# A change to a kernel

A Trainium2 kernel in Tile. Each change is traced through the code before it is run; then its result is given, and at the end why.

## The inputs

From the reference program:

~~~python
D_MODEL = 1024
BATCH = 1
SEQ = 512
DEPTH = 1
HEAD_DIM = 64
D_MIX = D_MODEL
NSA_WIDTH = D_MIX // 2
NSA_HEADS = NSA_WIDTH // HEAD_DIM
NSA_KV_HEADS = 2
NSA_GQA = NSA_HEADS // NSA_KV_HEADS
KV_WIDTH = NSA_KV_HEADS * HEAD_DIM
CMP_BLOCK = 32
CMP_STRIDE = 16
CMP_HIDDEN = 2 * HEAD_DIM
SEL_BLOCK = 64
SEL_TOPK = 16
WINDOW = 512
Q_BLOCK = 64
N_BRANCH = 3
RWKV_WIDTH = D_MIX - NSA_WIDTH
RWKV_HEADS = RWKV_WIDTH // HEAD_DIM
DECAY_LORA = 64
AAA_LORA = 64
GATE_LORA = 128
D_FF = 4 * D_MODEL
RMS_EPS = 1e-6
GN_EPS = HEAD_DIM * 1e-5
NEG_BIG = -1e30
FORCED_SCORE = 1e6
NSA_SIZES = (NSA_WIDTH,) + (KV_WIDTH,) * 6 + (NSA_HEADS * N_BRANCH,)
RWKV_SIZES = (RWKV_WIDTH,) * 3 + (DECAY_LORA, AAA_LORA, GATE_LORA)
NSA_COLS = sum(NSA_SIZES)
RWKV_COLS = sum(RWKV_SIZES)
D_IN_PROJ = NSA_COLS + RWKV_COLS
kernel_name = 'hybrid_nsa_rwkv7_layer'
_first_inputs = setup_inputs
_narrow_inputs = setup_inputs
~~~

The reference program's inputs, by name, type and shape:

~~~text
x: float32 [1, 512, 1024]
ln_mix_g: float32 [1, 1024]
w_in: float32 [1, 1024, 3096]
nsa_gate_b: float32 [1, 24]
q_norm_g: float32 [1, 64]
kc_norm_g: float32 [1, 64]
ks_norm_g: float32 [1, 64]
kw_norm_g: float32 [1, 64]
cmp_k_pos: float32 [1, 32, 64]
cmp_k_w1: float32 [1, 2048, 128]
cmp_k_w2: float32 [1, 128, 64]
cmp_v_pos: float32 [1, 32, 64]
cmp_v_w1: float32 [1, 2048, 128]
cmp_v_w2: float32 [1, 128, 64]
rwkv_mu: float32 [1, 1792]
rwkv_w0: float32 [1, 512]
rwkv_w2: float32 [1, 64, 512]
rwkv_a0: float32 [1, 512]
rwkv_a2: float32 [1, 64, 512]
rwkv_g2: float32 [1, 128, 512]
rwkv_k_k: float32 [1, 512]
rwkv_k_a: float32 [1, 512]
rwkv_r_k: float32 [1, 8, 64]
rwkv_lnx_w: float32 [1, 512]
rwkv_lnx_b: float32 [1, 512]
w_out: float32 [1, 1024, 1024]
ln_ffn_g: float32 [1, 1024]
w_ff1: float32 [1, 1024, 4096]
w_ff2: float32 [1, 4096, 1024]
~~~

## The kernel

This version passes the check below. Parts that the changes do not touch are left out, as marked.

~~~python
import math
from contextlib import ExitStack
import numpy as np
import concourse.bass as bass
import concourse.tile as tile
from concourse import mybir
from concourse._compat import with_exitstack
F32 = mybir.dt.float32
F32R = mybir.dt.float32r
I32 = mybir.dt.int32
AF = mybir.ActivationFunctionType
ALU = mybir.AluOpType
AX = mybir.AxisListType
T = 512
URGENT = (1, 2)
PIN_AT = -1
D = 1024
NT = 4
KD = 8
NSA = 1304
RW0 = 1304
DFF = 4096
DECAY = math.exp(-0.5)
BIG = 1e33
PLACES = {
    'wr': (2144, 2), 'wh': (2144, 3), 'wl': (2144, 3), 'n8': (8192, 4), 'c': (2048, 6),
    'zk': (2048, 4), 'zr': (2048, 4), 'zv': (2048, 4), 'e': (2080, 5),
    'ar': (2048, 4), 'uv': (2048, 4), 'ga': (2048, 2), 'yl': (2048, 4), 'qu': (2048, 1), 'lv': (2048, 1),
    'bk': (6144, 1), 'inv': (1024, 6), 'x1': (1024, 1), 'sn': (1024, 2), 'yy': (2048, 2), 'o': (2048, 1),
    'kt': (2048, 8), 'vh': (2048, 4), 'qq': (2048, 7), 'tb': (2048, 1), 'cs': (1024, 3), 'pcm': (512, 4),
}
C_ID = 0
C_GM = 128
C_TRI = 256
C_LM = 384
C_EYE = 544
C_IND = 576
C_BS = 578
C_HM = 1090
C_N1 = 1092
C_DIST = 0
C_CD = 512
C_CV = 640
C_SLQ = 641
C_SLM = 649
C_N2 = 657
def make_consts():
# ... lines 48 to 70 left out
    for e in range(2):
        for sl in range(2):
            m = (p[:, None] // 64 == e) & (p[None] // 64 == sl)
            c[:, C_BS + 128 * (2 * e + sl):C_BS + 128 * (2 * e + sl) + 128] = m
    c2[:, C_SLQ:C_SLQ + 8] = 2.0 ** np.arange(1, 9)
    c2[:, C_SLM:C_SLM + 8] = 2.0 ** -np.arange(1, 9)
    return np.concatenate([c, c2], axis=1)
@with_exitstack
def layer(ctx: ExitStack, tc: tile.TileContext, A, cst, out, dbg=None):
    nc = tc.nc
    PSUM = bass.MemoryType.PSUM
    V, S, G, PE = nc.vector, nc.scalar, nc.gpsimd, nc.tensor
    def dump(name, ap):
        if dbg and name in dbg:
            nc.sync.dma_start(dbg[name], ap)
    def bc(ap, shape):
        return ap.to_broadcast(shape)
    clock = [0.0]
    done = {}
    urgent = []
    PEE = mybir.EngineType.PE
    def pin(first, k0):
        new = [i_ for i_ in nc.cur_bb.bb.instructions[k0:] if i_.engine == PEE]
        if not new:
            return
        if first:
            urgent[:] = [new[PIN_AT if PIN_AT < 0 else min(PIN_AT, len(new) - 1)]]
        elif urgent:
            for i_ in new:
                tc.add_manual_dep(i_, urgent[0].name,
                                  mybir.DependencyInfo(mybir.DependencyClass.NoSync, mybir.DependencyReason.DATA),
                                  reason="order")
    def merge(streams):
        live = [[pr, n, g_, clock[0], None] for n, (pr, g_) in enumerate(streams)]
        while live:
            for s_ in live:
                if s_[4] is not None and s_[4]():
                    s_[4] = None
                    s_[3] = max(s_[3], clock[0])
            can = [s_ for s_ in live if s_[4] is None]
            assert can, [s_[0] for s_ in live]
            ready = [s_ for s_ in can if s_[3] <= clock[0]]
            if not ready:
                clock[0] = min(s_[3] for s_ in can)
                continue
            s_ = min(ready, key=lambda z: (z[0], z[1]))
            k0 = len(nc.cur_bb.bb.instructions)
            try:
                r_ = next(s_[2])
            except StopIteration:
                r_ = None
            pin(s_[0] in URGENT, k0)
            if r_ is None:
                live.remove(s_)
                continue
            if callable(r_):
                s_[4] = r_
            else:
                clock[0] += r_[0]
                s_[3] = clock[0] + r_[1]
    cp = ctx.enter_context(tc.tile_pool(name="cp", bufs=1))
    sm = ctx.enter_context(tc.tile_pool(name="sm", bufs=2))
    up = ctx.enter_context(tc.tile_pool(name="up", bufs=1))
    psA = ctx.enter_context(tc.tile_pool(name="psA", bufs=1, space=PSUM))
    def bank(tag, n):
        return lambda shape, name, dt=F32: psA.tile(shape, dt, name=name, tag=tag, bufs=n)
    ps, pq_, pz_, pa_, pb_ = bank("ps", 2), bank("pq", 1), bank("pz", 1), bank("pa", 2), bank("pb", 2)
    def at(place, shape, name, dt=F32):
        size, n = PLACES[place]
        assert int(np.prod(shape[1:])) * 4 <= size
        return up.tile(shape, dt, name=name, tag=place, bufs=n)
    def cycle(*places):
        k = [0]
        def f(shape, name, dt=F32):
            k[0] += 1
            return at(places[(k[0] - 1) % len(places)], shape, name, dt)
        return f
    def small(n, name):
        return sm.tile([128, n], F32, name=name, tag=name)
    X = [[at('kt', [128, 512], "x") for _ in range(2)] for _ in range(NT)]
    def load_x(i):
        for b in range(2):
            nc.sync.dma_start(X[i][b], A['x'][0, i * 128:(i + 1) * 128, b * 512:(b + 1) * 512])
    for i in range(NT):
        load_x(i)
    CT = cp.tile([128, C_N1], F32, name="CT")
    nc.scalar.dma_start(CT, cst[:, 0:C_N1])
    ident = CT[:, C_ID:C_ID + 128]
    GM = CT[:, C_GM:C_GM + 128]
    TRI = CT[:, C_TRI:C_TRI + 128]
    IND = CT[:, C_IND:C_IND + 2]
    def gain_load(src, place):
        g_ = [at(place[b], [128, 512], "gain") for b in range(2)]
        for b in range(2):
            nc.scalar.dma_start(g_[b], src[0:1, b * 512:(b + 1) * 512].partition_broadcast(128))
        return g_
    g1 = gain_load(A['ln_mix_g'], ('vh', 'vh'))
    NV = 70
    vrow = at('vh', [NV, 128], "vrow")
    o = 0
    VO = {}
    def vload(key, src, rows):
        nonlocal o
        VO[key] = o
        nc.scalar.dma_start(vrow[o:o + rows, :], src)
        o += rows
    def vload_perm(key, src):
        nonlocal o
        VO[key] = o
        for p in range(2):
            nc.scalar.dma_start(
                vrow[o + 2 * p:o + 2 * p + 2, :].rearrange("e (f d) -> e f d", f=2),
                src[p * 256:(p + 1) * 256].rearrange("(f e d) -> e f d", f=2, e=2))
        o += 4
# ... lines 185 to 188 left out
    for key, nm in (('kk', 'rwkv_k_k'), ('ka', 'rwkv_k_a')):
        vload(key, A[nm][0].rearrange("(k p) -> k p", p=128), 4)
    vload('rk', A['rwkv_r_k'][0].rearrange("(f e) d -> f (e d)", e=2), 4)
    vload_perm('lnw', A['rwkv_lnx_w'][0])
    vload_perm('lnb', A['rwkv_lnx_b'][0])
    vload('pk', A['cmp_k_pos'][0].rearrange("(a e) d -> a (e d)", e=2), 16)
    vload('pv', A['cmp_v_pos'][0].rearrange("(a e) d -> a (e d)", e=2), 16)
    nv = o
    pvec = ps([128, nv], "pvec")
    PE.transpose(pvec, vrow[0:nv, :], ident[0:nv, 0:nv])
    VEC = cp.tile([128, nv], F32, name="VEC")
    V.tensor_copy(VEC, pvec)
    def vec(key, j=0, n=1):
        return VEC[:, VO[key] + j:VO[key] + j + n]
    OMU = cp.tile([128, 14], F32, name="OMU")
    V.tensor_scalar(OMU, vec('mu', 0, 14), -1.0, 1.0, op0=ALU.mult, op1=ALU.add)
    KAH = cp.tile([128, 4], F32, name="KAH")
    V.tensor_scalar(KAH, vec('ka', 0, 4), 0.5, None, op0=ALU.mult)
    KAC = cp.tile([128, 4], F32, name="KAC")
    V.tensor_scalar(KAC, vec('ka', 0, 4), -0.5, 1.0, op0=ALU.mult, op1=ALU.add)
    def rsqrt(v, n, key, p=128):
        y = small(n, "rs_y" + key)[0:p]
        t = small(n, "rs_t" + key)[0:p]
        V.tensor_scalar(y.bitcast(I32), v.bitcast(I32), 1, None, op0=ALU.logical_shift_right)
        V.tensor_scalar(y.bitcast(I32), y.bitcast(I32), -1, 0x5f3759df, op0=ALU.mult, op1=ALU.add)
        for _ in range(3):
            V.scalar_tensor_tensor(t, y, -0.5, y, op0=ALU.mult, op1=ALU.mult)
            V.tensor_tensor(t, t, v, op=ALU.mult)
            V.scalar_tensor_tensor(y, t, 1.5, y, op0=ALU.add, op1=ALU.mult)
        return y
    w_raw, w_hi, w_lo = cycle('wr'), cycle('wh'), cycle('wl')
    def split(raw, shape, hi=None, lo=None):
        hi = (hi or w_hi)(shape, "whi", F32R)
        lo = (lo or w_lo)(shape, "wlo", F32R)
        S.copy(hi, raw)
        V.tensor_tensor(lo, raw, hi.bitcast(F32), op=ALU.subtract)
        return hi, lo
    def wload(src, a, b, perm=False, hi=None, lo=None):
        raw = w_raw([128, a, b], "wraw")
        nc.sync.dma_start(raw, src)
        if not perm:
            return split(raw, [128, a, b], hi, lo)
        hi = w_hi([128, a, b], "whi", F32R)
        lo = w_lo([128, a, b], "wlo", F32R)
        for k in range(a):
            r_ = raw[:, k].rearrange("p (f e d) -> p e f d", f=2, e=2)
            h_ = hi[:, k].rearrange("p (e f d) -> p e f d", f=2, e=2)
            S.copy(h_, r_)
            V.tensor_tensor(lo[:, k].rearrange("p (e f d) -> p e f d", f=2, e=2), r_, h_.bitcast(F32),
                            op=ALU.subtract)
        return hi, lo
    def mm3(o_, l, r, first, last):
        PE.matmul(o_, l[0], r[0], start=first, stop=False)
        PE.matmul(o_, l[0], r[1], start=False, stop=False)
        PE.matmul(o_, l[1], r[0], start=False, stop=last)
    def norm_T(i, x_, gain, NH_, NL_, place, pool):
# ... lines 245 to 252 left out
        for b in range(2):
            V.scalar_tensor_tensor(tmp[b], x_[b], rs, gain[b], op0=ALU.mult, op1=ALU.mult)
            pt = pool([128, 4, 128], "pt")
            for kk in range(4):
                PE.transpose(pt[:, kk, :], tmp[b][:, kk * 128:(kk + 1) * 128], ident)
            S.copy(NH_[b][:, i], pt)
            V.tensor_tensor(NL_[b][:, i], pt, NH_[b][:, i].bitcast(F32), op=ALU.subtract)
    XH = [at('n8', [128, NT, 4, 128], "XH", F32R) for _ in range(2)]
    XL = [at('n8', [128, NT, 4, 128], "XL", F32R) for _ in range(2)]
    for i in range(NT):
        norm_T(i, X[i], g1, XH, XL, 'qq', pa_)
    def xk(k, i0=0, i1=NT):
        return XH[k // 4][:, i0:i1, k % 4, :], XL[k // 4][:, i0:i1, k % 4, :]
    def xt(k, i):
        return XH[k // 4][:, i, k % 4, :], XL[k // 4][:, i, k % 4, :]
    w_in = A['w_in'][0].rearrange("(k p) n -> p k n", p=128)
    t4 = lambda ap: ap.rearrange("p (i t) -> p i t", t=128)
    SG = at('c', [128, T], "SG")
    THA = at('c', [128, T], "THA")
    XA = at('c', [128, T], "XA")
# ... lines 273 to 275 left out
    SEL = THA[96:104, :].rearrange("p (a b) -> p a b", b=64)
    RST = XA[96:104, :].rearrange("p (i t) -> p i t", i=NT)
# ... lines 278 to 281 left out
    for p in range(2):
        for e in range(2):
            nc.scalar.dma_start(
                G2P[:, 2 * p + e, :].rearrange("r (f d) -> r f d", f=2),
                A['rwkv_g2'][0][:, p * 256:(p + 1) * 256].rearrange("r (f e d) -> r e f d", f=2, e=2)[:, e])
    G.tensor_copy(SEL, bc(ident[96:104, 96:104].unsqueeze(2), [8, 8, 64]))
    Z = {}
    sh_at = cycle('yy', 'yy', 'o')
    def shift_mix(pa, m, outs):
        tmp = sh_at([128, T], "sh")
        G.memset(tmp[:, 0:1], 0.0)
        S.activation(tmp[:, 1:T], pa[:, 0:T - 1], AF.Copy, scale=vec('mu', m))
        n = T // len(outs)
        for i, o_ in enumerate(outs):
            V.scalar_tensor_tensor(o_, pa[:, i * n:(i + 1) * n], OMU[:, m:m + 1], tmp[:, i * n:(i + 1) * n],
                                   op0=ALU.mult, op1=ALU.add)
    BLOCKS = [(RW0 + 6 * 256, 256, False), (RW0 + 512, 256, False), (RW0 + 768, 256, False), (RW0, 256, False),
              (RW0 + 256, 256, False), (RW0 + 1024, 256, True), (RW0 + 1280, 256, True), (512, 256, False),
              (768, 268, False), (1036, 268, False), (0, 256, False), (256, 256, False)]
    PIECES = [(c0, n, perm, h) for c0, n, perm in BLOCKS for h in range(4)]
# ... lines 302 to 304 left out
    def piece(c0, h):
        while len(ahead) < 3 and pos_[0] < len(PIECES):
            c_, n, perm, h_ = PIECES[pos_[0]]
            first = pos_[0] < 4
            ahead.append((c_, h_, wload(w_in[:, 2 * h_:2 * h_ + 2, c_:c_ + n], 2, n, perm,
                                        cycle('zv') if first else None, cycle('zr') if first else None)))
            pos_[0] += 1
        c_, h_, w_ = ahead.pop(0)
        assert (c_, h_) == (c0, h)
        return w_
    def feat_cols(c0, use, halves=False):
        turn[0] ^= 1
        pas = [(pa_, pb_)[turn[0]]([128, T], "pa") for _ in range(2)]
        W = []
        for a in range(2 if halves else 1):
            i0, i1 = (2 * a, 2 * a + 2) if halves else (0, NT)
            for h in range(4):
                if a == 0:
                    W.append(piece(c0, h))
                hi, lo = W[h]
                for kk in range(2):
                    k = 2 * h + kk
                    for j in range(2):
                        js = slice(j * 128, (j + 1) * 128)
                        mm3(t4(pas[j])[:, i0:i1], (hi[:, kk, js], lo[:, kk, js]), xk(k, i0, i1), k == 0, k == KD - 1)
                yield 2.6 * (i1 - i0) / NT, 0.0
        for j in range(2):
            use(j, pas[j])
    def zt(kind):
        Z[kind] = [at('z' + kind, [128, 4, 128], kind) for _ in range(NT)]
    def rw_in():
        WA = at('e', [128, T], "WA")
        yield from feat_cols(RW0 + 6 * 256, lambda j, pa: shift_mix(pa, 12 + j, [WA if j == 0 else SG]), halves=True)
        S.activation(THA[0:64, :], WA[0:64, :], AF.Tanh)
        S.copy(XA[0:64, :], WA[64:128, :])
        G.memset(THA[64:65, :], 1.0)
        G.memset(XA[64:65, :], 1.0)
        S.activation(SG, SG, AF.Tanh, scale=0.5)
        V.tensor_scalar(SG, SG, 0.5, 0.5, op0=ALU.mult, op1=ALU.add)
        pss = ps([128, NT, 8], "pss")
        def use_k(f, pa):
            shift_mix(pa, 4 + f, [z_[:, f, :] for z_ in Z['k']])
            sq = at('e', [128, NT, 128], "sq")
            for i in range(NT):
                S.activation(sq[:, i, :], Z['k'][i][:, f, :], AF.Square, scale=vec('kk', f))
            for i in range(NT):
                PE.matmul(pss[:, i, 2 * f:2 * f + 2], sq[:, i, :], IND, start=True, stop=True)
        zt('k')
        for b in range(2):
            yield from feat_cols(RW0 + (2 + b) * 256, lambda j, pa: use_k(2 * b + j, pa))
        yield 0.0, 0.0
        vss = small(32, "vss")
# ... lines 357 to 359 left out
        for b in range(2):
            yield from feat_cols(RW0 + b * 256,
                                 lambda j, pa: shift_mix(pa, 2 * b + j, [z_[:, 2 * b + j, :] for z_ in Z['r']]))
        prt = ps([8, NT, 128], "prt")
        for i in range(NT):
            PE.transpose(prt[:, i, :], rsk[:, 8 * i:8 * i + 8], ident)
        S.copy(RST, prt)
        done['rw_kr'] = 1
    def rw_v():
        yield lambda: 'rw_kr' in done
        zt('v')
        for b in range(2):
            yield from feat_cols(RW0 + (4 + b) * 256,
                                 lambda j, pa: shift_mix(pa, 8 + 2 * b + j, [z_[:, 2 * b + j, :] for z_ in Z['v']]))
        done['rw_in'] = 1
    cv = lambda ap, c: ap[:, :, c * 64:(c + 1) * 64]
    c8 = lambda ap: ap.rearrange("p f (c t) -> p (f c) t", c=2)
    ROW = (slice(0, 64), slice(64, 128))
    ST = {}
    state = {'S': None}
    YR = [None] * NT
    def rw_prep(i):
        yield lambda: 'rw_kr' in done and (i < 1 or ('inv', i - 1) in done) and (i < 2 or ('chain', i - 2) in done)
        st = ST[i] = {}
        tok = slice(i * 128, (i + 1) * 128)
        ZR, ZK = Z['r'][i], Z['k'][i]
        pu = ps([128, 512], "pu")
        PE.matmul(pu, THA[0:65, tok], W2A[0:65, :], start=True, stop=True)
        u1 = at('e', [128, 512], "u1")
        S.activation(u1, pu, AF.Tanh, scale=0.5)
        V.tensor_scalar(u1, u1, 1.0, None, op0=ALU.add)
        yield 0.9, 2.6
        pc = ps([128, 4, 128], "pc")
        for f in range(4):
            PE.matmul(pc[:, f, :], u1[:, f * 128:(f + 1) * 128], TRI, start=True, stop=True)
        PP = at('e', [128, 8, 65], "PP")
        IP = at('e', [128, 8, 64], "IP")
        DC = sm.tile([128, 8], F32, name="DC", tag="DC")
        G.memset(PP[:, :, 0:1], 1.0)
        S.activation(PP[:, :, 1:65], c8(pc), AF.Exp, scale=-0.5 * DECAY)
        S.activation(IP, c8(pc), AF.Exp, scale=0.5 * DECAY)
        G.tensor_copy(DC, PP[:, :, 64])
        pa = ps([128, 4, 128], "paa")
        for f in range(4):
            PE.matmul(pa[:, f, :], A2A[:, f * 128:(f + 1) * 128], XA[0:65, tok], start=True, stop=True)
        ta = at('e', [128, 4, 128], "ta")
        S.activation(ta, pa, AF.Tanh, scale=0.5)
        pb = ps([128, 4, 128], "pb")
        for f in range(4):
            PE.matmul(pb[:, f, :], SEL[:, 2 * f:2 * f + 2, :].rearrange("r a b -> r (a b)"),
                      RST[:, i, :], start=True, stop=True)
        kkn = at('e', [128, 4, 128], "kkn")
        mk = at('e', [128, 4, 128], "mk")
        for f in range(4):
            V.scalar_tensor_tensor(kkn[:, f, :], ZK[:, f, :], vec('kk', f), pb[:, f, :], op0=ALU.mult, op1=ALU.mult)
            V.tensor_scalar(mk[:, f, :], ta[:, f, :], KAH[:, f:f + 1], KAC[:, f:f + 1], op0=ALU.mult, op1=ALU.add)
        G.tensor_tensor(ZK, ZK, mk, op=ALU.mult)
        AR = [at('ar', [128, 4, 2, 64], "AR") for _ in range(2)]
        BK = at('bk', [128, 8, 3, 64], "BK")
        PPc = PP.rearrange("p (f c) t -> p f c t", c=2)
        for c in range(2):
            V.scalar_tensor_tensor(AR[c][:, :, 0, :], cv(kkn, c), -1.0, PPc[:, :, c, 0:64], op0=ALU.mult, op1=ALU.mult)
            G.tensor_tensor(AR[c][:, :, 1, :], cv(ZR, c), PPc[:, :, c, 1:65], op=ALU.mult)
        ba = at('e', [128, 4, 128], "ba")
        V.scalar_tensor_tensor(ba, ta, 1.0, kkn, op0=ALU.add, op1=ALU.mult)
        V.scalar_tensor_tensor(BK[:, :, 0, :], c8(ba), 0.5, IP, op0=ALU.mult, op1=ALU.mult)
        S.copy(BK[:, :, 2, :], BK[:, :, 0, :])
        G.tensor_tensor(BK[:, :, 1, :], c8(ZK), IP, op=ALU.mult)
        yield 2.6, 1.0
        yield lambda: i < 1 or ('prep', i - 1) in done
        GA = [at('ga', [128, 8, 64], f"GA{e}") for e in range(2)]
        YL = [[at('yl', [128, 4, 2, 64], f"YL{e}") for c in range(2)] for e in range(2)]
        for c in range(2):
            for e in range(2):
                pg = ps([128, 4, 2, 64], "pg")
                for f in range(4):
                    PE.matmul(pg[:, f], BK[ROW[e], 2 * f + c, e:e + 2, :].rearrange("p a b -> p (a b)"),
                              AR[c][ROW[e], f].rearrange("p a b -> p (a b)"), start=True, stop=True)
                cs = slice(4 * c, 4 * c + 4)
                V.tensor_tensor(GA[e][:, cs, :], pg[:, :, 0, :], bc(GM[:, None, 0:64], [128, 4, 64]), op=ALU.mult)
                V.tensor_tensor(YL[e][c][:, :, 1 - e, :], pg[:, :, 1, :], bc(GM[:, None, 64:128], [128, 4, 64]),
                                op=ALU.mult)
                yield 0.9, 0.0
        for e in range(2):
            pt = ps([128, 2, 4, 64], "ptb")
            for c in range(2):
                for f in range(4):
                    PE.transpose(pt[:, c, f, :], BK[ROW[e], 2 * f + c, e:e + 2, :].rearrange("p a b -> p (a b)"),
                                 ident[ROW[e], ROW[e]])
            for c in range(2):
                S.copy(YL[e][c][:, :, e, :], pt[:, c])
        yield 1.0, 2.5
        done['inv', i] = 1
        yield lambda: 'rw_in' in done
        ZV = Z['v'][i]
        pv = ps([128, 2, 2, 128], "pv")
        for c in range(2):
            for p in range(2):
                for e in range(2):
                    PE.matmul(pv[ROW[1 - e], c, p, :], ZV[:, 2 * p + e, c * 64:(c + 1) * 64], ident,
                              start=True, stop=True)
        UV = [at('uv', [128, 8, 64], f"UV{e}") for e in range(2)]
        for e in range(2):
            S.copy(UV[e][ROW[1 - e]], pv[ROW[1 - e]].rearrange("p c q (f d) -> p (c q f) d", f=2))
        rkp = at('e', [128, 4, 128], "rkp")
        for f in range(4):
            V.scalar_tensor_tensor(rkp[:, f, :], ZR[:, f, :], vec('rk', f), ZK[:, f, :], op0=ALU.mult, op1=ALU.mult)
        pbn = ps([128, 4, 128], "pbn")
        for p in range(2):
            for e in range(2):
                for sl in range(2):
                    PE.matmul(pbn[:, 2 * p + e, :], CT[:, C_BS + 128 * (2 * e + sl):C_BS + 128 * (2 * e + sl) + 128],
                              rkp[:, 2 * p + sl, :], start=sl == 0, stop=sl == 1)
        V.tensor_tensor(ZV, pbn, ZV, op=ALU.mult)
        yield 3.0, 0.0
        QL = at('inv', [128, 8, 32], "QL")
        for g in range(4):
            rows = slice(32 * g, 32 * g + 32)
            f_ = V.tensor_copy if g % 2 else S.copy
            f_(QL[rows], GA[g // 2][rows, :, 32 * (g % 2):32 * (g % 2) + 32])
        def qm(l):
            t_ = at('inv', [128, 8, 32], "qm")
            (G if l else V).tensor_tensor(t_, QL, bc(CT[:, None, C_LM + 32 * l:C_LM + 32 * l + 32], [128, 8, 32]), op=ALU.mult)
            return t_
        Q = at('inv', [128, 8, 32], "Q")
        V.tensor_tensor(Q, qm(0), bc(CT[:, None, C_EYE:C_EYE + 32], [128, 8, 32]), op=ALU.add)
        def tr(q):
            t_ = at('inv', [128, 8, 32], "Tn")
            V.transpose(t_.rearrange("p a b -> p (a b)"), q.rearrange("p a b -> p (a b)"))
            return t_
        Tm = tr(Q)
        def mm32(o_, l, r):
            for b_ in range(8):
                for g in range(4):
                    rows = slice(32 * g, 32 * g + 32)
                    PE.matmul(o_[rows, b_, :], l[rows, b_, :], r[rows, b_, :], start=True, stop=True)
        for l in range(1, 5):
            pz = ps([128, 8, 32], "pz")
            mm32(pz, qm(l), Tm)
            Zt = at('inv', [128, 8, 32], "Z")
            S.copy(Zt, pz)
            yield 0.9, 0.9
            pd = ps([128, 8, 32], "pd")
            mm32(pd, Q, Zt)
            Tn = at('inv', [128, 8, 32], "Tn")
            V.tensor_tensor(Tn, Tm, pd, op=ALU.add)
            Tm = Tn
            Q = tr(Tm)
            yield 0.9, 1.4
        pz = ps([128, 8, 32], "pz")
        for b_ in range(8):
            for e in range(2):
                r0, r1 = slice(64 * e, 64 * e + 32), slice(64 * e + 32, 64 * e + 64)
                PE.matmul(pz[r1, b_, :], GA[e][r0, b_, 32:64], Tm[r0, b_, :], start=True, stop=True)
        Zt = at('inv', [128, 8, 32], "Z")
        for e in range(2):
            r1 = slice(64 * e + 32, 64 * e + 64)
            S.copy(Zt[r1], pz[r1])
        yield 0.5, 0.9
        px = ps([128, 8, 32], "px")
        for b_ in range(8):
            for e in range(2):
                r0, r1 = slice(64 * e, 64 * e + 32), slice(64 * e + 32, 64 * e + 64)
                PE.matmul(px[r0, b_, :], Zt[r1, b_, :], Q[r1, b_, :], start=True, stop=True)
        yield 0.5, 1.0
        QU = at('qu', [128, 8, 64], "QU")
        for h in range(2):
            V.tensor_scalar(QU[:, :, 32 * h:32 * h + 32], Q, CT[:, C_HM + h:C_HM + h + 1], None, op0=ALU.mult)
        for e in range(2):
            r0 = slice(64 * e, 64 * e + 32)
            S.copy(QU[r0, :, 32:64], px[r0])
        pl = ps([128, 8, 64], "pl")
        for b_ in range(8):
            for e in range(2):
                PE.matmul(pl[ROW[e], b_, :], GA[e][ROW[1 - e], b_, :], UV[e][ROW[1 - e], b_, :], start=True, stop=True)
        LV = at('lv', [128, 8, 64], "LV")
        S.copy(LV, pl)
        st.update(DC=DC, AR=AR, UV=UV, YL=YL, QU=QU, LV=LV, ZV=ZV)
        yield 0.9, 1.2
        done['prep', i] = 1
    def rw_chain(q):
        i, c = divmod(q, 2)
        st = ST[i]
        cs = slice(4 * c, 4 * c + 4)
        S_ = state['S']
        AR, UV, YL, QU, LV, DC = (st[k] for k in ('AR', 'UV', 'YL', 'QU', 'LV', 'DC'))
        if c == 0:
            st['YY'] = at('yy', [128, 8, 64], "YY")
        YY = st['YY']
        if q:
            pp = pq_([128, 4, 64], "pp")
            for f in range(4):
                for e in range(2):
                    PE.matmul(pp[ROW[e], f, :], AR[c][ROW[e], f, 0, :], S_[ROW[e], f, :], start=True, stop=True)
            yield 0.7, 0.8
            X1 = at('x1', [128, 4, 64], "X1")
            V.tensor_tensor(X1, pp, LV[:, cs, :], op=ALU.add)
        else:
            X1 = LV[:, cs, :]
        pu = pq_([128, 4, 64], "puu")
        for f in range(4):
            for e in range(2):
                PE.matmul(pu[ROW[e], f, :], QU[ROW[e], 4 * c + f, :], X1[ROW[e], f, :], start=True, stop=True)
        S.copy(UV[0][ROW[0], cs, :], pu[ROW[0]])
        V.tensor_copy(UV[1][ROW[1], cs, :], pu[ROW[1]])
        yield 0.7, 0.8
        py = pq_([128, 2, 4, 64], "py")
        for f in range(4):
            for e in range(2):
                uv = UV[e][:, 4 * c + f, :]
                if q:
                    PE.matmul(py[ROW[1 - e], e, f, :], AR[c][ROW[e], f, 1, :], S_[ROW[e], f, :],
                              start=True, stop=False)
                PE.matmul(py[ROW[1 - e], e, f, :], YL[e][c][:, f, 1 - e, :], uv, start=not q, stop=True)
                PE.matmul(py[ROW[e], e, f, :], YL[e][c][:, f, e, :], uv, start=True, stop=True)
        if q < 7:
            Sn = at('sn', [128, 4, 64], "Sn")
            dec = DC[:, c::2].unsqueeze(2)
            for e in range(2):
                if q:
                    V.tensor_tensor(Sn[ROW[e]], py[ROW[e], e], S_[ROW[e]], op=ALU.add)
                else:
                    V.tensor_copy(Sn[ROW[e]], py[ROW[e], e])
            V.tensor_tensor(Sn, Sn, bc(dec, [128, 4, 64]), op=ALU.mult)
            state['S'] = Sn
        for e in range(2):
            S.copy(YY[ROW[1 - e], cs, :], py[ROW[1 - e], e])
        yield 1.8, 1.5
    def rw_out(i):
        st = ST[i]
        YY = st['YY']
        mean = small(8, "mean")
        V.tensor_reduce(mean, YY, axis=AX.X, op=ALU.add)
        V.tensor_scalar(mean, mean, 1.0 / 64, None, op0=ALU.mult)
        V.tensor_tensor(YY, YY, bc(mean.unsqueeze(2), [128, 8, 64]), op=ALU.subtract)
# ... lines 595 to 597 left out
        V.tensor_reduce(var, sq, axis=AX.X, op=ALU.add)
        V.tensor_scalar(var, var, 1.0 / 64, 64e-5, op0=ALU.mult, op1=ALU.add)
        rs = rsqrt(var, 8, 'o')
        V.tensor_tensor(YY, YY, bc(rs.unsqueeze(2), [128, 8, 64]), op=ALU.mult)
        yield 0.0, 5.0
        pt = ps([128, 2, 2, 2, 64], "pty")
        for c in range(2):
            for p in range(2):
                PE.transpose(pt[:, c, p].rearrange("p a b -> p (a b)"),
                             YY[:, 4 * c + 2 * p:4 * c + 2 * p + 2, :].rearrange("p a b -> p (a b)"), ident)
        Y1 = at('o', [128, 4, 128], "Y1")
        for p in range(2):
            for e in range(2):
                S.activation(Y1[:, 2 * p + e, :].rearrange("p (c t) -> p c t", c=2), pt[:, :, p, 1 - e, :],
                             AF.Identity, bias=vec('lnb', 2 * p + e), scale=vec('lnw', 2 * p + e))
        G.tensor_tensor(Y1, Y1, st['ZV'], op=ALU.add)
        pgt = ps([128, 4, 128], "pgt")
        for kt in range(4):
            PE.matmul(pgt[:, kt, :], G2P[:, kt, :], SG[:, i * 128:(i + 1) * 128], start=True, stop=True)
        YR[i] = at('zk', [128, 4, 128], "YR")
        V.tensor_tensor(YR[i], Y1, pgt, op=ALU.mult)
# ... lines 619 to 621 left out
    def rw_scan():
        for i in range(NT):
            yield lambda: ('prep', i) in done
            yield from rw_chain(2 * i)
            yield from rw_chain(2 * i + 1)
            done['chain', i] = 1
    def rw_outs():
        for i in range(NT):
            yield lambda: ('chain', i) in done
            yield from rw_out(i)
    CT2 = cp.tile([128, C_N2], F32, name="CT2")
    nc.scalar.dma_start(CT2, cst[:, C_N1:C_N1 + C_N2])
    identr = cp.tile([128, 128], F32R, name="identr")
    DIST = CT2[:, C_DIST:C_DIST + 512]
    GK = cp.tile([128, 3, 64], F32, name="GK")
    GB = cp.tile([128, 24], F32, name="GB")
    GT = cp.tile([128, NT, 24], F32, name="GT")
    KCT = cp.tile([128, 2, 32], F32, name="KCT")
    VCM = cp.tile([128, 2, 4, 64], F32, name="VCM")
    W2C = cp.tile([128, 2, 64], F32, name="W2C")
    KT, VH, QT = {}, {}, {}
    YN = [None] * NT
    def nsa_consts():
        gq = at('cs', [128, 4, 64], "gq")
        for j, nm in enumerate(('q_norm_g', 'ks_norm_g', 'kw_norm_g', 'kc_norm_g')):
            nc.scalar.dma_start(gq[:, j, :], A[nm][0:1, :].partition_broadcast(128))
        for j in range(3):
            V.scalar_tensor_tensor(GK[:, j, :], gq[:, 0, :], -0.125, gq[:, 1 + j, :], op0=ALU.mult, op1=ALU.mult)
        nc.scalar.dma_start(GB, A['nsa_gate_b'][0:1, :].partition_broadcast(128))
        V.tensor_copy(identr, ident)
    def tok_cols(c0, n, use):
        pas = [(pa_ if i < 2 else pb_)([128, 512], "pa") for i in range(NT)]
        for h in range(4):
            hi, lo = piece(c0, h)
            for kk in range(2):
                k = 2 * h + kk
                for i in range(NT):
                    mm3(pas[i][:, 0:n], xt(k, i), (hi[:, kk, :], lo[:, kk, :]), k == 0, k == KD - 1)
                yield 1.4, 0.0
        for i in range(NT):
            use(i, pas[i][:, 0:n])
    def compress(kind, ckv):
        w1 = [at('kt', [128, 4, 128], "cw1") for _ in range(4)]
        w1v = A[('cmp_k_w1', 'cmp_v_w1')[kind]][0].rearrange("(a p) h -> p a h", p=128)
        for a_ in range(4):
            nc.sync.dma_start(w1[a_], w1v[:, 4 * a_:4 * a_ + 4])
        w2 = W2C[:, kind, :]
        nc.sync.dma_start(w2, A[('cmp_k_w2', 'cmp_v_w2')[kind]][0])
        XP = []
        for a in range(2):
            pos = vec('pk' if kind == 0 else 'pv', 8 * a, 8)
            xp = at('qq', [128, 8, 2, 31], "XP")
            for kv in range(2):
                x2 = ckv[kv][:, 16 * a:T]
                src = bass.AP(tensor=x2.tensor, offset=x2.offset, ap=[x2.ap[0], [2, 8], [16, 31]])
                G.tensor_tensor(xp[:, :, kv, :], src, bc(pos.unsqueeze(2), [128, 8, 31]), op=ALU.add)
            XP.append(xp)
        yield 0.0, 4.0
        ph = pz_([62, 128], "ph")
        for a_ in range(16):
            PE.matmul(ph, XP[a_ // 8][:, a_ % 8].rearrange("p a b -> p (a b)"), w1[a_ // 4][:, a_ % 4, :],
                      start=a_ == 0, stop=a_ == 15)
        t1 = at('cs', [62, 128], "t1")
        gl = at('cs', [62, 128], "gl")
        S.activation(t1, ph, AF.Square)
        V.tensor_scalar(t1, t1, 0.044715, 1.0, op0=ALU.mult, op1=ALU.add)
        V.tensor_tensor(t1, t1, ph, op=ALU.mult)
        S.activation(t1, t1, AF.Tanh, scale=math.sqrt(2.0 / math.pi))
        V.scalar_tensor_tensor(gl, t1, 1.0, ph, op0=ALU.add, op1=ALU.mult)
        yield 3.4, 3.0
        pgl = pz_([128, 2, 31], "pgl")
        PE.transpose(pgl.rearrange("p k n -> p (k n)"), gl, ident[0:62, 0:62])
        gt = at('cs', [128, 2, 32], "gt")
        G.memset(gt[:, :, 31:32], 0.0)
        S.copy(gt[:, :, 0:31], pgl)
        yield 0.2, 1.0
        pc_ = pz_([32, 2, 64], "pc_")
        for kv in range(2):
            PE.matmul(pc_[:, kv, :], gt[:, kv, :], w2, start=True, stop=True)
        cm = at('cs', [32, 2, 64], "cm")
        S.activation(cm, pc_, AF.Copy, scale=0.5)
        yield 0.5, 5.0
        if kind == 0:
            sq = at('cs', [32, 2, 64], "cms")
            S.activation(sq, cm, AF.Square)
            s2 = small(2, "s2")
            V.tensor_reduce(s2[0:32], sq, axis=AX.X, op=ALU.add)
            V.tensor_scalar(s2[0:32], s2[0:32], 1.0 / 64, 1e-6, op0=ALU.mult, op1=ALU.add)
            r2 = rsqrt(s2[0:32], 2, 'c', p=32)
            V.tensor_tensor(cm, cm, bc(r2.unsqueeze(2), [32, 2, 64]), op=ALU.mult)
            cd = at('cs', [32, 2, 2, 64], "cd")
            for h in range(2):
                V.tensor_tensor(cd[:, :, h, :], cm, bc(GK[0:32, None, 2, :], [32, 2, 64]), op=ALU.mult)
            pkt = pz_([128, 2, 32], "pkt")
            for kv in range(2):
                PE.transpose(pkt[:, kv, :], cd[:, kv].rearrange("p a b -> p (a b)"), ident[0:32, 0:32])
            S.copy(KCT, pkt)
        else:
            G.memset(VCM, 0.0)
            for h in range(4):
                G.tensor_copy(VCM[32 * h:32 * h + 32, :, h, :], cm)
        done['cmp', kind] = 1
    def compress_both(ckv):
        for kind in range(2):
            yield from compress(kind, ckv[kind])
    def keys(b, kb):
        sq = at('qq', [128, NT * 2, 64], "sqk")
        k8 = kb.rearrange("p i k d -> p (i k) d")
        S.activation(sq, k8, AF.Square)
        s8 = small(8, "s8")
        V.tensor_reduce(s8, sq, axis=AX.X, op=ALU.add)
        V.tensor_scalar(s8, s8, 1.0 / 64, 1e-6, op0=ALU.mult, op1=ALU.add)
        r8 = rsqrt(s8, 8, 'kk')
        V.tensor_tensor(k8, k8, bc(r8.unsqueeze(2), [128, 8, 64]), op=ALU.mult)
        V.tensor_tensor(k8, k8, bc(GK[:, None, b, :], [128, 8, 64]), op=ALU.mult)
        KD = [[at('qq', [128, 4, 2, 64], "KD", F32R) for _ in range(2)] for _ in range(2)]
        for a in range(2):
            src = bc(k8[:, 4 * a:4 * a + 4].unsqueeze(2), [128, 4, 2, 64])
            S.copy(KD[0][a], src)
            V.tensor_tensor(KD[1][a], src, KD[0][a].bitcast(F32), op=ALU.subtract)
        yield 0.0, 7.0
        for hl in range(2):
            for kv in range(2):
                pk_ = pz_([128, 4, 128], "pk_", F32R)
                for i in range(NT):
                    PE.transpose(pk_[:, i, :], KD[hl][i // 2][:, 2 * (i % 2) + kv].rearrange("p a b -> p (a b)"), identr)
                KT[b, kv, hl] = at('kt', [128, NT, 128], "KT", F32R)
                S.copy(KT[b, kv, hl], pk_)
                yield 0.9, 0.0
        done['keys', b] = 1
    def queries(g, QR):
        sl = slice(16 * g, 16 * g + 16)
        s16 = small(16, "s16")
        for a in range(2):
# ... lines 756 to 767 left out
        for i in range(NT):
            QD = at('qq', [128, 4, 2, 64], "QD", F32R)
            qn = QR[i // 2][:, i % 2].rearrange("p (h d) -> p h d", d=64)
            S.copy(QD[:, :, 0, :], qn)
            V.tensor_tensor(QD[:, :, 1, :], qn, QD[:, :, 0, :].bitcast(F32), op=ALU.subtract)
            pq = pz_([128, 4, 128], "pq", F32R)
            for h in range(4):
                PE.transpose(pq[:, h, :], QD[:, h].rearrange("p a b -> p (a b)"), identr)
            QT[i, g] = at('qq', [128, 4, 128], "QT", F32R)
            S.copy(QT[i, g], pq)
            yield 0.9, 0.3
            done['q', i, g] = 1
    def nsa_in():
        yield lambda: 'rw_in' in done
        nsa_consts()
        ckv = [[at('qq', [128, T], "x2") for _ in range(2)] for _ in range(2)]
        def cmp_in(j, pa):
            for kv in range(2):
                S.copy(ckv[j][kv][0:64, :], pa[ROW[kv], :])
                V.tensor_copy(ckv[j][kv][64:128, 0:T - 1], pa[ROW[kv], 1:T])
        yield from feat_cols(512, cmp_in)
        more.append((5, compress_both(ckv)))
# ... lines 790 to 792 left out
        def kv_parts(b, i, pa, o0):
            n = pa.shape[1]
            segs = [(0, 128, 'k', 0), (128, 256, 'v', 0), (256, 384, 'k', 1), (384, 512, 'v', 1), (512, 536, 'g', 0)]
            for s0, s1, kd, br in segs:
# ... lines 797 to 800 left out
                if kd == 'k':
                    S.copy(kb[br][:, i].rearrange("p k d -> p (k d)")[:, a0 - s0:a1 - s0], src)
                elif kd == 'v':
                    assert (a0, a1) == (s0, s1)
                    s3 = src.rearrange("p (k d) -> p k d", k=2)
                    v_ = VH[i][:, 2 * br:2 * br + 2]
                    S.copy(v_[:, :, 0, :], s3)
                    V.tensor_tensor(v_[:, :, 1, :], s3, v_[:, :, 0, :].bitcast(F32), op=ALU.subtract)
                else:
                    V.tensor_tensor(GT[:, i], src, GB, op=ALU.add)
        for b in range(2):
            yield from tok_cols(768 + 268 * b, 268, lambda i, pa: kv_parts(b, i, pa, 268 * b))
            if b == 0:
                more.append((5, keys(0, kb[0])))
        more.append((5, keys(1, kb[1])))
        g_ = GT.rearrange("p i c -> p (i c)")
        S.activation(g_, g_, AF.Tanh, scale=0.5)
        V.tensor_scalar(g_, g_, 0.5, 0.5, op0=ALU.mult, op1=ALU.add)
# ... lines 819 to 821 left out
        for g in range(2):
            QR = [at('qq', [128, 2, 256], "QR") for _ in range(2)]
            yield from tok_cols(256 * g, 256, lambda i, pa: S.copy(QR[i // 2][:, i % 2], pa))
            more.append((5, queries(g, QR)))
        done['nsa_in'] = 1
    AT = {}
    UNITS = [(i, g) for i in range(NT) for g in range(2)]
    def attns(f_):
        for i, g in UNITS:
            yield from f_(i, g)
    def attn_scores(i, g):
        yield lambda: (UNITS.index((i, g)) < 2 or ('attn',) + UNITS[UNITS.index((i, g)) - 2] in done) and all(k in done for k in ('gates', ('cmp', 0), ('cmp', 1), ('keys', 0), ('keys', 1), ('q', i, g)))
        w = (i + 1) * 128
        hb = max(1, 512 // w) if w != 384 else 1
        gts = GT[:, i].rearrange("p (h b) -> p b h", b=3)[:, :, 4 * g:4 * g + 4]
        Qt = QT[i, g]
        pcs = pa_([128, 4, 32], "pcs")
        for h in range(4):
            PE.matmul(pcs[:, h, :], Qt[:, h, :].bitcast(F32), KCT[:, g, :], start=True, stop=True)
        pc = at('pcm', [128, 4, 32], "pcm")
        V.tensor_tensor(pc, pcs, bc(CT2[:, None, C_CD + 32 * i:C_CD + 32 * i + 32], [128, 4, 32]), op=ALU.add)
        mnc = small(4, "mnc")
        V.tensor_reduce(mnc, pc, axis=AX.X, op=ALU.min)
        V.tensor_tensor(pc, pc, bc(mnc.unsqueeze(2), [128, 4, 32]), op=ALU.subtract)
        V.tensor_tensor(pc, pc, bc(CT2[:, C_SLM + 4 * g:C_SLM + 4 * g + 4].unsqueeze(2), [128, 4, 32]), op=ALU.mult)
        S.activation(pc, pc, AF.Exp, scale=-1.0)
        zc = small(4, "zc")
        V.tensor_reduce(zc, pc, axis=AX.X, op=ALU.add)
        V.reciprocal(zc, zc)
        V.tensor_tensor(zc, zc, gts[:, 0], op=ALU.mult)
        V.tensor_tensor(pc, pc, bc(zc.unsqueeze(2), [128, 4, 32]), op=ALU.mult)
        yield 0.9, 0.0
        P, DG = [], []
        for br in range(2):
            P_ = at('n8', [128, 4, 512], "P")
# ... lines 857 to 873 left out
            dg = at('wr', [128, 4, 128], "dg")
            G.tensor_tensor(dg, bc(ident[:, None, :], [128, 4, 128]), bc(z.unsqueeze(2), [128, 4, 128]), op=ALU.mult)
            P.append(P_)
            DG.append(dg)
        pct = pb_([128, 128], "pct")
        PE.transpose(pct, pc.rearrange("p h n -> p (h n)"), ident)
        pcT = at('pcm', [128, 128], "pcT")
        S.copy(pcT, pct)
# ... lines 882 to 888 left out
        pv = pz_([128, 512], "pv")
# ... lines 890 to 919 left out
    WO = {}
    Y2 = [[None, None] for _ in range(NT)]
    NH, NL = [], []
    YS = {}
    WPL = [['uv'] * 4 + ['ar'] * 4 + ['ga'] * 2 + ['yl'] * 4 + ['qu', 'lv'], ['kt'] * 8 + ['qq'] * 7 + ['o']]
# ... lines 925 to 941 left out
    def ysplit():
        nxt = cycle(*['c'] * 6 + ['yy'] * 2)
        for i in range(NT):
            yield lambda: ('attn', i, 0) in done and ('attn', i, 1) in done and ('prep', NT - 1) in done
            YS['n', i] = split(YN[i], [128, 4, 128], nxt, cycle('vh'))
        for i in range(NT):
            yield lambda: ('out', i) in done
            YS['r', i] = split(YR[i], [128, 4, 128], nxt, cycle('e'))
# ... lines 950 to 962 left out
    def norms():
        yield lambda: ('attn', NT - 1, 1) in done and ('op', 0, 1) in done
        NH.extend(at('n8', [128, NT, 4, 128], "NH", F32R) for _ in range(2))
        NL.extend(at('n8', [128, NT, 4, 128], "NL", F32R) for _ in range(2))
        g2.extend(gain_load(A['ln_ffn_g'], ('qu', 'lv')))
        for i in range(NT):
            yield lambda: ('op', i, 1) in done
            norm_T(i, Y2[i], g2, NH, NL, 'uv', pb_)
            yield 2.0, 0.0
    more = []
    g2 = []
    def spawn():
        while True:
            if 'nsa_in' in done:
                return
            yield 0.0, 1.0
    def late(pr, gens):
        return gens
# ... lines 981 to 1015 left out
    H = []
    def nk(k, i0, i1):
        return NH[k // 4][:, i0:i1, k % 4, :], NL[k // 4][:, i0:i1, k % 4, :]
    w_raw = cycle('wr', 'wr', 'tb')
# ... lines 1020 to 1027 left out
    def weights():
        while jobs and len(got) < 4:
            got.append(jobs.pop(0)())
        return got.pop(0)
    h_at = cycle(*['uv'] * 4 + ['ar'] * 4 + ['ga'] * 2 + ['c'] * 6 + ['vh'] * 4 + ['kt'] * 8 + ['qq'] * 4)
    for b in range(16):
        pas = [(pb_ if b % 2 else ps)([128, T], "pa") for _ in range(2)]
        W = []
# ... lines 1036 to 1069 left out
_INS = ['x', 'ln_mix_g', 'w_in', 'nsa_gate_b', 'q_norm_g', 'kc_norm_g', 'ks_norm_g', 'kw_norm_g',
# ... lines 1071 to 1073 left out
def kernel(**inputs):
# ... lines 1075 to 1078 left out
    for name in _INS:
        a = np.ascontiguousarray(inputs[name])
        arrays[f"in_{name}_dram"] = a
        args[name] = nc.dram_tensor(f"in_{name}_dram", a.shape, mybir.dt.from_np(a.dtype), kind="ExternalInput").ap()
    c = make_consts()
    arrays["in_consts_dram"] = c
    cst = nc.dram_tensor("in_consts_dram", c.shape, F32, kind="ExternalInput").ap()
    out = nc.dram_tensor("out_0_dram", (1, T, D), F32, kind="ExternalOutput").ap()
# ... lines 1087 to 1091 left out
~~~

## The check

Each version is built for the chip and then run in the instruction-level simulator with its race detector on. The run must end, and the outputs must be finite and agree with the reference within bounds. A version can fail by a data race, a semaphore race, a deadlock, NaN or inf, wrong values, a read of memory that it has not written, or a refusal by the build. The simulator fills memory that was never written with NaN and refuses most reads of bytes that still belong to an earlier tile. Tile gives a tile its slot at its first write; tiles of one tag take their slots in the order in which the code first writes them, while other ready work may be reordered; a deadlock over slots is found when the kernel is built.

## Change 1, to the kernel above

~~~diff
--- before.py
+++ after.py
@@ -14,6 +14,7 @@
 T = 512
 URGENT = (1, 2)
 PIN_AT = -1
+LF, LA, PF = 1.0, 1.0, 1.0
 D = 1024
 NT = 4
 KD = 8
@@ -126,8 +127,8 @@
             if callable(r_):
                 s_[4] = r_
             else:
-                clock[0] += r_[0]
-                s_[3] = clock[0] + r_[1]
+                clock[0] += r_[0] * (PF if s_[0] in URGENT else 1)
+                s_[3] = clock[0] + r_[1] * (LF if s_[0] in URGENT else 1) + (LA if s_[0] in URGENT else 0)
     cp = ctx.enter_context(tc.tile_pool(name="cp", bufs=1))
     sm = ctx.enter_context(tc.tile_pool(name="sm", bufs=2))
     up = ctx.enter_context(tc.tile_pool(name="up", bufs=1))
@@ -327,7 +328,7 @@
                     for j in range(2):
                         js = slice(j * 128, (j + 1) * 128)
                         mm3(t4(pas[j])[:, i0:i1], (hi[:, kk, js], lo[:, kk, js]), xk(k, i0, i1), k == 0, k == KD - 1)
-                yield 2.6 * (i1 - i0) / NT, 0.0
+                    yield 1.3 * (i1 - i0) / NT, 0.0
         for j in range(2):
             use(j, pas[j])
     def zt(kind):
@@ -450,28 +451,31 @@
                 S.copy(YL[e][c][:, :, e, :], pt[:, c])
         yield 1.0, 2.5
         done['inv', i] = 1
-        yield lambda: 'rw_in' in done
-        ZV = Z['v'][i]
-        pv = ps([128, 2, 2, 128], "pv")
-        for c in range(2):
+        def values():
+            ZV = Z['v'][i]
+            pv = ps([128, 2, 2, 128], "pv")
+            for c in range(2):
+                for p in range(2):
+                    for e in range(2):
+                        PE.matmul(pv[ROW[1 - e], c, p, :], ZV[:, 2 * p + e, c * 64:(c + 1) * 64], ident,
+                                  start=True, stop=True)
+            UV = [at('uv', [128, 8, 64], f"UV{e}") for e in range(2)]
+            for e in range(2):
+                S.copy(UV[e][ROW[1 - e]], pv[ROW[1 - e]].rearrange("p c q (f d) -> p (c q f) d", f=2))
+            rkp = at('e', [128, 4, 128], "rkp")
+            for f in range(4):
+                V.scalar_tensor_tensor(rkp[:, f, :], ZR[:, f, :], vec('rk', f), ZK[:, f, :], op0=ALU.mult, op1=ALU.mult)
+            pbn = ps([128, 4, 128], "pbn")
             for p in range(2):
                 for e in range(2):
-                    PE.matmul(pv[ROW[1 - e], c, p, :], ZV[:, 2 * p + e, c * 64:(c + 1) * 64], ident,
-                              start=True, stop=True)
-        UV = [at('uv', [128, 8, 64], f"UV{e}") for e in range(2)]
-        for e in range(2):
-            S.copy(UV[e][ROW[1 - e]], pv[ROW[1 - e]].rearrange("p c q (f d) -> p (c q f) d", f=2))
-        rkp = at('e', [128, 4, 128], "rkp")
-        for f in range(4):
-            V.scalar_tensor_tensor(rkp[:, f, :], ZR[:, f, :], vec('rk', f), ZK[:, f, :], op0=ALU.mult, op1=ALU.mult)
-        pbn = ps([128, 4, 128], "pbn")
-        for p in range(2):
-            for e in range(2):
-                for sl in range(2):
-                    PE.matmul(pbn[:, 2 * p + e, :], CT[:, C_BS + 128 * (2 * e + sl):C_BS + 128 * (2 * e + sl) + 128],
-                              rkp[:, 2 * p + sl, :], start=sl == 0, stop=sl == 1)
-        V.tensor_tensor(ZV, pbn, ZV, op=ALU.mult)
-        yield 3.0, 0.0
+                    for sl in range(2):
+                        PE.matmul(pbn[:, 2 * p + e, :], CT[:, C_BS + 128 * (2 * e + sl):C_BS + 128 * (2 * e + sl) + 128],
+                                  rkp[:, 2 * p + sl, :], start=sl == 0, stop=sl == 1)
+            V.tensor_tensor(ZV, pbn, ZV, op=ALU.mult)
+            st.update(UV=UV, ZV=ZV)
+        if i:
+            values()
+            yield 3.0, 0.0
         QL = at('inv', [128, 8, 32], "QL")
         for g in range(4):
             rows = slice(32 * g, 32 * g + 32)
@@ -528,13 +532,18 @@
         for e in range(2):
             r0 = slice(64 * e, 64 * e + 32)
             S.copy(QU[r0, :, 32:64], px[r0])
+        if not i:
+            yield lambda: 'rw_in' in done
+            values()
+            yield 3.0, 0.5
+        UV = st['UV']
         pl = ps([128, 8, 64], "pl")
         for b_ in range(8):
             for e in range(2):
                 PE.matmul(pl[ROW[e], b_, :], GA[e][ROW[1 - e], b_, :], UV[e][ROW[1 - e], b_, :], start=True, stop=True)
         LV = at('lv', [128, 8, 64], "LV")
         S.copy(LV, pl)
-        st.update(DC=DC, AR=AR, UV=UV, YL=YL, QU=QU, LV=LV, ZV=ZV)
+        st.update(DC=DC, AR=AR, YL=YL, QU=QU, LV=LV)
         yield 0.9, 1.2
         done['prep', i] = 1
     def rw_chain(q):
@@ -657,7 +666,8 @@
                 k = 2 * h + kk
                 for i in range(NT):
                     mm3(pas[i][:, 0:n], xt(k, i), (hi[:, kk, :], lo[:, kk, :]), k == 0, k == KD - 1)
-                yield 1.4, 0.0
+                    if i % 2:
+                        yield 0.7, 0.0
         for i in range(NT):
             use(i, pas[i][:, 0:n])
     def compress(kind, ckv):
@@ -676,6 +686,7 @@
                 src = bass.AP(tensor=x2.tensor, offset=x2.offset, ap=[x2.ap[0], [2, 8], [16, 31]])
                 G.tensor_tensor(xp[:, :, kv, :], src, bc(pos.unsqueeze(2), [128, 8, 31]), op=ALU.add)
             XP.append(xp)
+        done['xp', kind] = 1
         yield 0.0, 4.0
         ph = pz_([62, 128], "ph")
         for a_ in range(16):
@@ -725,6 +736,7 @@
         for kind in range(2):
             yield from compress(kind, ckv[kind])
     def keys(b, kb):
+        yield lambda: ('xp', 1) in done
         sq = at('qq', [128, NT * 2, 64], "sqk")
         k8 = kb.rearrange("p i k d -> p (i k) d")
         S.activation(sq, k8, AF.Square)
~~~

### Trace

1. The diff, hunk by hunk.
   - Constants `LF, LA, PF = 1.0, 1.0, 1.0`.
   - `merge`: urgent streams wake 1.0 later after each timed yield; `PF` and `LF` multiply by one.
   - `feat_cols`: the yield moves into the `kk` loop, 1.3 instead of 2.6. PSUM tags `pa`/`pb`, weight tags `wh`/`wl`.
   - `rw_prep`: `yield lambda: 'rw_in' in done` is removed before the values part, which becomes `values()` (`ps`, `uv`, `e`, `zv`). It runs at the old place for i>=1, and after `QU` behind the `rw_in` gate for i=0.
   - `st.update` is split; `UV = st['UV']`.
   - `tok_cols`: a 0.7 yield after i=1 and i=3.
   - `compress`: `done['xp', kind] = 1`.
   - `keys`: a gate on `('xp', 1)`; tag `qq`.

2. Names and scope. `values` closes over `i`, `st`, `ZR`, `ZK`, all set earlier in the same generator. `ZV` and `UV` are local to it and leave through `st.update(UV=UV, ZV=ZV)`. For i=0 the call sits before `UV = st['UV']`; for i=1,2,3 `if i: values()` comes earlier. `rw_chain` reads keys AR, UV, YL, QU, LV, DC, and `rw_out` reads `st['ZV']`; all are present by `done['prep', i]`. Closed.

3. Does `Z['v'][i]` exist for i>=1 without the removed gate? `rw_prep(1)` passes `yield lambda: i < 1 or ('prep', i - 1) in done` before GA, ahead of `values()`. `done['prep', 0]` is set only after prep 0 passed `'rw_in' in done`, and `rw_v` sets that after both `shift_mix` blocks. For i=2 and 3 the same holds through prep 1 and 2. The removed wait is implied, and the writes to ZV precede the reads in code.

4. Does the inverse of block 0 read anything that `values()` produces? QL reads GA; `qm` reads QL and CT; Tm, Q, `pz`, `pd`, `px` read only GA, `qm`, CT, Q, Tm, `pd` and Zt, the copy of `pz`; QU reads Q, CT and `px`. UV is first read by `pl`, now after the call. In `pl`, GA rows ROW[1-e] meet `UV[e][ROW[1 - e]]`, exactly the half that `S.copy(UV[e][ROW[1 - e]], ...)` writes. The other half is written by the chain before `py` reads all of it. No unwritten bytes.

5. Slots while prep 0 is parked at its late gate. `ps` has two banks: `px` was read by `S.copy(QU[r0, :, 32:64], px[r0])` before the gate, so no bank is held open. `inv`: Q's last read is in QU, also before. Held, of block 0's tiles, are GA (2 of 2), YL (4 of 4), AR (2 of 4), QU (1 of 1), DC (1 of 2) and its `zr` and `zk` tiles. `rw_v` uses `pa`/`pb`, `zv`, weight tags and `yy`/`yy`/`o`, none of those held. So `rw_v` cannot depend on prep 0 for a slot.

6. Could prep 1, started at `('inv', 0)`, block prep 0? Its first part uses `ps`, `e`, `ar` 3 and 4, `bk`, `DC` 2 of 2. BK of block 0 is last read by the `ptb` transposes, before `done['inv', 0]`. It then stops at `('prep', 0)` with AR and PP-derived results finished; PP, IP, `ta`, `kkn`, `mk`, `ba` all have their last reads before that stop. So `rkp` of block 0 later finds an `e` slot: 5 slots, none held for ever. The old code also let prep 1 reach this point while prep 0 waited for `rw_in`.

7. `ZK` of block 0: `G.tensor_tensor(ZK, ZK, mk)` precedes `rkp` in code. `YR[0]`, the next `zk` tile, is first written in `rw_out(0)`, after chain 0 and therefore after `rkp`. `V.tensor_tensor(ZV, pbn, ZV)` follows the `pv` matmuls that read ZV. Tile tracks both.

8. The added 1.0 latency. It changes only which stream emits next. Prep 1 emits YL and QU on tags whose slots chain 0 reads. Suppose prep 1 emits `QU` before chain q=1 has emitted its `pu`: the write then waits for readers that stand later in code. Those readers need `pq`, `x1`, `sn`, `yy` and block 0 tiles, none supplied by prep 1, so no cycle forms. `pin` adds edges only from later non-urgent PE work to an earlier urgent instruction, never forward. The gates on `chain` i-2 and `prep` i-1 remain, so at most two blocks share uv, ar and DC.

9. `feat_cols` with a yield in mid piece. Trip h=0: kk=0 issues `k == 0` as start for both j, yields, kk=1 accumulates; last trip h=3, kk=1 is k=7 with stop. Could another stream touch the bank between? `pas` own two banks of one tag until `use`; other streams at this time use `ps`, `pq` or `pz`. Per the Trainium skill's PSUM page a start clears the bits of its own 2 KiB bank on the written quadrants only, so groups in other banks are safe. With `halves=True` the second half starts only after k=7 of the first half, whose finished data keeps its values. hi/lo in W stay live by reference; halves uses the four `zv`/`zr` tiles as before. The time still sums to 2.6 per h.

10. `tok_cols`: yields after i=1 and i=3, total 1.4. Four banks (2 `pa`, 2 `pb`) are all its own; `attn_scores`, which also uses `pa_`, is gated on `('q', i, g)`. By the gate alone (0, 0) could overlap the g=1 `tok_cols`, and `pcs` could be emitted between trips, unless the priorities, which are not all printed, forbid it. Then `pcs` needs a `pa` slot that is released by `use`, which stands later in code but does not need `pcs`; the groups never share a bank. By the gate alone this was possible at the old yields too.

11. `keys` gate. Is it ever unsatisfied for good? `compress_both` is appended before either `keys`, has no gate of its own, and sets `('xp', 1)` in kind 1. So `merge`'s `assert can` is safe if both run, and a serial runner has it set already. `run_more` is left out.

12. `qq`, 7 slots: four x2, XP kind 0 makes six, XP kind 1 takes the seventh and one x2 freed by kind 0. After the gate, x2 is fully read, so `sqk` and four KD (5 tiles) follow XP tiles whose `ph` reads need only `pz`, `w1` on `kt`. Without the gate KD could precede XP 1; the gate takes that order away. Could the delay let QR and QT of g=0 come before KD of `keys(1)`, 2+4 and then KD's 4 against 7? `keys(1)` becomes available a whole `tok_cols` (11.2) before `queries(0)`, and its gate refers to an event near the start of the KV columns. The priorities are partly unseen, so this stays a small residual.

13. Weighing. No operand, dtype, shape or pool size changes. The riskiest new access is `values()` for i=0 after the inverse, closed by the `rw_in` gate and by `pl` standing after it. The remaining risk is a slot deadlock from altered emission order over `qq` or `yl`, for which the printed lines show no cycle. The forecast is a pass.

Verdict before the run: it passes the check (chance of passing: 77 in 100).

### Result

The version passed the check.

## Why change 1 passed

A near version deadlocked:

~~~text
DeadlockException: Deadlock detected!
Tile KD_1903 (needed by I-1907, InstTensorTensor from kernel.py::742) is waiting for a slot of tag 'qq' of pool 'up' (bufs=7); all of that tag's slots are held by KD_1900, KD_1901, KD_1902, kb_1495, kb_1496, x2_1300, x2_1301.
Tile pa_2958 (needed by I-2968, InstMatmult from kernel.py::242) is waiting for a slot of tag 'pa' (without tag= or offset=, a tile's tag is its name) of pool 'psA' (bufs=2); all of that tag's slots are held by pa_2604, pa_2605.
Tile pa_2960 (needed by I-2974, InstMatmult from kernel.py::242) is waiting for a slot of tag 'pb' of pool 'psA' (bufs=2); all of that tag's slots are held by pa_2606, pa_2607.
[cut]
~~~

From that version to this one (the hunks that bear on the fault; 6 others are left out):

~~~diff
--- before.py
+++ after.py
@@ -678,4 +687,5 @@
                 G.tensor_tensor(xp[:, :, kv, :], src, bc(pos.unsqueeze(2), [128, 8, 31]), op=ALU.add)
             XP.append(xp)
+        done['xp', kind] = 1
         yield 0.0, 4.0
         ph = pz_([62, 128], "ph")
@@ -727,4 +737,5 @@
             yield from compress(kind, ckv[kind])
     def keys(b, kb):
+        yield lambda: ('xp', 1) in done
         sq = at('qq', [128, NT * 2, 64], "sqk")
         k8 = kb.rearrange("p i k d -> p (i k) d")
~~~

The weakest place is tag `qq`, with 7 slots. `compress` kind 1 writes its `XP` tiles there, and only those writes make the last reads of the two kind-1 `x2` tiles. If `keys(0, ...)` is emitted first, its four KD tiles precede those `XP` tiles in the tag's order. The near version's message shows this: KD_1903 waits while KD_1900, KD_1901, KD_1902, kb_1495, kb_1496, x2_1300 and x2_1301 hold all 7 slots. The two x2 are likely kind 1, since the message does not name their readers. They need an `XP` slot queued behind KD_1903, and neither kb tile is free: `keys(0, kb[0])` still reads one for its KD tiles, and the other is kept for `keys(1, kb[1])`. The `pa`/`pb` waits are likely consequences.

`yield lambda: ('xp', 1) in done` in `keys`, set after both `XP` tiles, forces the other order. By then every x2 reader is emitted, and the kind-1 `XP` tiles are freed by the `ph` matmuls, which need no `qq` slot, so kb (2), `sqk` (1) and KD (4) make exactly 7. The deciding rule is the task's stated slot order for one tag, together with the message.

The starting kernel has no gate and passed. Only its emission order can have protected it, and its clock differs in `LA` and the yields. No run of the gate alone is shown. The `values()` move is closed by its `rw_in` gate for i=0 and by the chain through `('prep', i - 1)` for the others.

On a chip. No chip run of this version is shown, and a pass in the simulator leaves that open.

The trace in hindsight. Step 12 decided it: it says "Without the gate KD could precede XP 1", which is the near failure. Two flaws stand there. It counts "sqk and four KD (5 tiles)" but omits the two kb tiles that the message shows in `qq`; the total is 7. It is false that the gate's event lies "near the start of the KV columns": kind 0's yields total at least 17.1 before XP of kind 1, while the yields of the KV columns sum to 22.4 and `keys(0)` is appended after 11.2. Step 10's "possible at the old yields too" is false for the stop after i=1 in the first trip, where the `pb` tiles are unwritten. The result settles the `qq` and `yl` doubts. Step 11 rested on `run_more`; step 12 on the unseen kb lines and priorities.

To carry over. When a change alters the emission times of generator streams that share a tag, list every tile alive in it, and check that the tile whose write frees an older one is emitted before another stream fills the remaining slots.
